# A change to a kernel

A Trainium2 kernel in raw Bass. Each change is traced through the code before it is run; then its result is given, and at the end why.

## The inputs

From the reference program:

~~~python
D_MODEL = 1024
BATCH = 1
SEQ = 1024
DEPTH = 1
D_HEAD = 64
N_HEADS_TOTAL = D_MODEL // D_HEAD
D_MIX = N_HEADS_TOTAL * D_HEAD
N_HEADS_DSA = N_HEADS_TOTAL // 2
N_HEADS_FOX = N_HEADS_TOTAL - N_HEADS_DSA
N_IDX_HEADS = 4
D_IDX = 64
TOP_K_MAX = 256
ROPE_THETA = 500000.0
ROT_DIM = D_HEAD // 4
ROT_DIM_IDX = D_IDX // 4
D_FF = ((8 * D_MODEL // 3 + 255) // 256) * 256
BLOCK_Q_FOX = 128
BLOCK_Q_DSA = 64
N_MOD = 6
RMS_EPS = 1e-6
SPLIT_SIZES = (
    N_HEADS_DSA * D_HEAD,
    N_HEADS_DSA * D_HEAD,
    N_HEADS_DSA * D_HEAD,
    N_IDX_HEADS * D_IDX,
    D_IDX,
    N_IDX_HEADS,
    N_HEADS_FOX * D_HEAD,
    N_HEADS_FOX * D_HEAD,
    N_HEADS_FOX * D_HEAD,
    N_HEADS_FOX,
)
D_IN = int(sum(SPLIT_SIZES))
SPLIT_POINTS = [int(v) for v in np.cumsum(SPLIT_SIZES)[:-1]]
kernel_name = "hymba_dsa_fox_adaln_block"
_drawn_inputs = setup_inputs
def setup_inputs(seed: int = 0) -> dict:
    key = jax.random.key(seed)
    ks = jax.random.split(key, 16)
    f32 = jnp.float32
    nrm = lambda k, shape, s: jax.random.normal(k, shape, f32) * s
    x = jax.random.normal(ks[0], (BATCH, SEQ, D_MODEL), f32)
    c = jax.random.normal(ks[1], (BATCH, D_MODEL), f32)
    offset = jax.random.randint(ks[2], (BATCH, 1), 0, 1024, dtype=jnp.int32)
    positions = (offset + jnp.arange(SEQ, dtype=jnp.int32)[None, :]).astype(jnp.int32)
    return {
        "x": x,
        "c": c,
        "positions": positions,
        "ada_w": nrm(ks[3], (DEPTH, D_MODEL, N_MOD * D_MODEL), 0.5 * D_MODEL ** -0.5),
        "ada_b": nrm(ks[4], (DEPTH, N_MOD * D_MODEL), 0.02),
        "norm_attn_g": 1.0 + nrm(ks[5], (DEPTH, D_MODEL), 0.02),
        "w_in": nrm(ks[6], (DEPTH, D_MODEL, D_IN), D_MODEL ** -0.5),
        "b_forget": 2.0 + nrm(ks[7], (DEPTH, N_HEADS_FOX), 0.5),
        "dsa_norm_g": 1.0 + nrm(ks[8], (DEPTH, N_HEADS_DSA * D_HEAD), 0.02),
        "fox_norm_g": 1.0 + nrm(ks[9], (DEPTH, N_HEADS_FOX * D_HEAD), 0.02),
        "w_out": nrm(ks[10], (DEPTH, D_MIX, D_MODEL), D_MIX ** -0.5),
        "norm_ffn_g": 1.0 + nrm(ks[11], (DEPTH, D_MODEL), 0.02),
        "w_gate": nrm(ks[12], (DEPTH, D_MODEL, D_FF), D_MODEL ** -0.5),
        "w_up": nrm(ks[13], (DEPTH, D_MODEL, D_FF), D_MODEL ** -0.5),
        "w_down": nrm(ks[14], (DEPTH, D_FF, D_MODEL), D_FF ** -0.5),
        "final_norm_g": 1.0 + nrm(ks[15], (D_MODEL,), 0.02),
    }
def setup_inputs(seed=0):
    import zlib
    import numpy as np
    out = dict(_drawn_inputs(seed))
    spreads = {}
    factors = {'norm_attn_g': 4.594,
     'dsa_norm_g': 8.0,
     'fox_norm_g': 8.0,
     'norm_ffn_g': 8.0,
     'final_norm_g': 2.867}
    for name, (base, spread) in spreads.items():
        noise = np.random.default_rng([zlib.crc32(name.encode()), seed]).standard_normal(out[name].shape)
        drawn = base * np.exp(spread * noise) if base else spread * noise
        out[name] = __import__('jax').numpy.asarray(drawn.astype(out[name].dtype))
    for name, factor in factors.items():
        out[name] = (out[name] * factor).astype(out[name].dtype)
    return out
~~~

## The kernel

This version passes the check below. Parts that the changes do not touch are left out, as marked.

~~~python
from contextlib import ExitStack
import numpy as np
import concourse.bass as bass
from concourse import mybir
F32 = mybir.dt.float32
F32R = mybir.dt.float32r
I32 = mybir.dt.int32
ALU = mybir.AluOpType
ACT = mybir.ActivationFunctionType
P = 128
SEQ = 1024
D = 1024
TT = SEQ // P
KT = D // P
# ... lines 15 to 25 left out
BANK = 512
GW = NH * DH
IDXW = IH * DH + DH + IH + NH
COL_IDX = 3 * GW
COL_FOX = COL_IDX + IH * DH + DH + IH
COL_F = COL_FOX + 3 * GW
BIG = 1e30
TINY = 2.0 ** -126
EXPONENTS = [64, 64, 64, 32, 16, 8, 4, 2, 1]
MANTISSA = 23
CHOICE_GROUPS = [(2, 3, 4), (5, 6, 7)]
SOFT = DH ** -0.5
CHUNK_COL = [COL_IDX, COL_FOX, COL_FOX + GW, COL_FOX + 2 * GW, 0, GW, 2 * GW]
NC = len(CHUNK_COL)
PIECES = 4
N_PROJ = NC * PIECES
N_OUT = KT
N_FFN0 = N_PROJ + N_OUT
FIRST_TOPK = TOPK // P
UNITS = 2 * NH * TT
def sel_off(t):
    return P * t * (t + 1) // 2
def proj_order():
    order = [("tile", 0, t) for t in range(TT)]
    order.insert(TT // 2, ("second half",))
# ... lines 51 to 56 stand in the diff
            order.append(("tile", ch, t))
            order += between.get((ch, t), [])
    return order
PROJ_ORDER = proj_order()
RMAGIC = 1.5 * 2.0 ** 23
PI_IN = 3.1415925
INV_FREQ = np.float32(THETA) ** (-np.arange(0, ROT, 2, dtype=np.float32) / ROT)
TWO_PI_A = 6.28125
# ... lines 65 to 78 stand in the diff
def transposes_plan():
    order = [("P", 0, part) for part in range(4)]
    for s in range(UNITS + 2):
        hd, t = divmod(s, TT)
        if s < UNITS and 1 <= t <= 4 and hd + 1 < 2 * NH:
            order.append(("P", hd + 1, t - 1))
        if s in MOD_UNITS:
            order.append(("M", MOD_UNITS.index(s)))
        if s >= 2:
            order += [("T", s - 2, b) for b in range(len(halves(P * ((s - 2) % TT + 1))))]
    return order
def build(nc, x, c, positions, ada_w, ada_b, norm_attn_g, w_in, b_forget, dsa_norm_g, fox_norm_g,
          w_out, norm_ffn_g, w_gate, w_up, w_down, final_norm_g, out):
    x, c, positions, out = x[0], c[0], positions[0], out[0]
    ada_w, ada_b, w_in, w_out = ada_w[0], ada_b[0], w_in[0], w_out[0]
    w_gate, w_up, w_down = w_gate[0], w_up[0], w_down[0]
    qkv = nc.dram_tensor("qkv_scratch", (NC - 1, SEQ, GW), F32, kind="Internal").ap()
    cum_dram = nc.dram_tensor("cum_scratch", (2, NH, SEQ), F32, kind="Internal").ap()
    plan = transposes_plan()
    group_no = {g: n for n, g in enumerate(plan)}
    key_groups = [n for n, g in enumerate(plan) if g[0] == "P" and g[2] >= 2]
    with ExitStack() as ctx:
        def sem(name):
            return ctx.enter_context(nc.semaphore(name))
        def alloc(stack, name, shape, dt=F32):
# ... lines 104 to 114 left out
        cact = alloc(ctx, "cact", [P, KT])
# ... lines 116 to 153 left out
        g1b = at(32, "g1b", [P, D])
        g2b = at(36, "g2b", [P, D])
# ... lines 156 to 160 left out
        mod23 = at(84, "mod23", [P, 2, D])
        adat = at(92, "adat", [P, D])
        marks_d = at(96, "marks_d", [P, 2, SEQ])
        adar = at(96, "adar", [P, 2, D])
# ... lines 165 to 201 left out
        mod_bias_in = sem("mod_bias_in")
        mod_in = [sem(f"mod_in{i}") for i in range(2)]
# ... lines 204 to 227 left out
        pj_ev = sem("pj_ev")
        ir_st = sem("ir_st")
        ix_hi = sem("ix_hi")
        ix_ready = sem("ix_ready")
        ix_pe = sem("ix_pe")
        ix_ev = sem("ix_ev")
        ix_kb = sem("ix_kb")
        sc_pe = sem("sc_pe")
        sc_relu = sem("sc_relu")
        sc_done = sem("sc_done")
        sc_mask = sem("sc_mask")
        tk_st = sem("tk_st")
        marks_free = sem("marks_free")
        tk_done = sem("tk_done")
        fg_v = sem("fg_v")
        fg_a = sem("fg_a")
        cum_pe = sem("cum_pe")
        cum_ev = sem("cum_ev")
        cumT_pe = sem("cumT_pe")
        cumT_ok = sem("cumT_ok")
        rope_d = sem("rope_d")
        qs_hi = sem("qs_hi")
        qs_ready = sem("qs_ready")
        kd_ready = sem("kd_ready")
# ... lines 252 to 258 stand in the diff
        ex_done = sem("ex_done")
        tp_pe = sem("tp_pe")
        tp_ev = sem("tp_ev")
        kb_ev = sem("kb_ev")
        pv_pe = sem("pv_pe")
        rv_ok = sem("rv_ok")
        on_done = sem("on_done")
        wo_in = [sem(f"wo_in{i}") for i in range(2)]
        ysum = sem("ysum")
        md_ev = sem("md_ev")
        ysq = sem("ysq")
        yroot = sem("yroot")
        yrstd = sem("yrstd")
        yn_ok = sem("yn_ok")
        yt_pe = sem("yt_pe")
        yt_act = sem("yt_act")
        yt_hi = sem("yt_hi")
        yt_lo = sem("yt_lo")
        op_pe = sem("op_pe")
        op_mul = sem("op_mul")
        x1_ok = sem("x1_ok")
        h2_root = sem("h2_root")
        h2_sq = sem("h2_sq")
        h2_rstd = sem("h2_rstd")
        h2_xn = sem("h2_xn")
# ... lines 284 to 311 left out
        def _(sp):
            def load_piece(n):
                ch, j = divmod(n, PIECES)
# ... lines 315 to 364 left out
            def load_cum(hd):
                if hd >= 2:
                    sp.wait_ge(qk_pe, TT * (hd - 1))
                sp.dma_start(CK[0:2, hd % 2, :].bitcast(F32), cum_dram[:, hd, :]).then_inc(ckb_in[hd % 2], 16)
                sp.dma_start(CQ[2:4, hd % 2, :].bitcast(F32), cum_dram[:, hd, :]).then_inc(ckb_in[hd % 2], 16)
            for ch in range(1, NC):
                if ch == 5:
                    for i in range(2):
                        sp.wait_ge(stage_out[i], 16 * 3 * TT // 2)
                    sp.wait_ge(sc_pe, IH * (TT - FIRST_TOPK))
                    load_heads(0)
                if ch == 6:
                    sp.wait_ge(strip_ok, 6)
                    sp.wait_ge(cum_out, 16)
                    load_cum(0)
                    load_cum(1)
                for t in range(TT):
                    q = TT * (ch - 1) + t
                    sp.wait_ge(pj_ev, TT * ch + t + 1)
                    sp.dma_start(qkv[ch - 1, t * P:(t + 1) * P, :], stage[:, q % 2, :]).then_inc(stage_out[q % 2], 16)
                    if t < PIECES and ch + 1 < NC:
                        load_piece(PIECES * (ch + 1) + t)
                if ch == 4:
                    sp.wait_ge(cumT_ok, 2)
                    sp.dma_start(cum_dram.rearrange("a h (t p) -> (h t) a p", p=P), cumT[:].bitcast(F32)).then_inc(cum_out, 16)
# ... lines 390 to 396 stand in the diff
            for i in range(2):
                sp.wait_ge(stage_out[i], 16 * (NC - 1) * TT // 2)
            sp.wait_ge(w_ready, N_PROJ)
            sp.wait_ge(pj_pe, NC * TT)
            sp.wait_ge(marks_free, 1)
            load_heads(1)
            sp.wait_ge(md_ms, 3)
            for i, dst in enumerate((g1b[0:1, :], mod23[0:1, 0, :], mod23[0:1, 1, :], g2b[0:1, :])):
                sp.dma_start(dst, ada_b[(2 + i) * D:(3 + i) * D].rearrange("(a n) -> a n", a=1)).then_inc(mod_bias_in, 16)
            n_mod = 0
            for hd in range(MOD_HEADS):
                if 1 <= hd and hd + 1 < NH:
                    load_cum(hd + 1)
                if hd == 5:
                    load_heads(2)
                if hd == 9:
                    load_heads(3)
                while n_mod < min(MOD_PER_HEAD * (hd + 1 - MOD_FIRST), 4 * KT):
                    load_mod(n_mod)
                    n_mod += 1
            for k in range(KT):
# ... lines 418 to 424 stand in the diff
                sp.dma_start(xr[:, t, :], x[t * P:(t + 1) * P, :]).then_inc(xr_in[t], 16)
            for j in range(2):
                src = (w_gate, w_up)[j][:, 0:P].rearrange("(k p) n -> p k n", p=P)
                sp.dma_start(raw2[:, j, :].rearrange("p (k n) -> p k n", k=KT), src).then_inc(raw_in[j], 16)
            for t in range(2, TT):
                sp.wait_ge(h2_pe, 2 * (t - 1))
                sp.dma_start(xr[:, t % 2, :], x[t * P:(t + 1) * P, :]).then_inc(xr_in[t % 2], 16)
            def load_gu(n, j, col):
                sp.wait_ge(w_ready, n - 1)
                src = (w_gate, w_up)[j % 2][:, bass.ds(col, P)].rearrange("(k p) n -> p k n", p=P)
                sp.dma_start(raw2[:, j % 2, :].rearrange("p (k n) -> p k n", k=KT), src).then_inc(raw_in[j % 2], 16)
            def load_down(n, j, row):
                sp.wait_ge(w_ready, n - 1)
                sp.dma_start(raw2[:, j % 2, :], w_down[bass.ds(row, P), :]).then_inc(raw_in[j % 2], 16)
            for j in (2, 3):
                load_gu(N_FFN0 + j, j, P)
            with sp.Fori(1, FI) as i:
                for j in range(4):
                    load_gu(N_FFN0 + 6 * i + j, j, (2 * i + j // 2) * P)
                for j in (4, 5):
                    load_down(N_FFN0 + 6 * i + j, j, (2 * i - 2 + j - 4) * P)
            for j in range(2):
                load_down(N_FFN0 + 6 * FI + j, j, (2 * FI - 2 + j) * P)
            sp.wait_ge(w_ready, N_FFN0 + 6 * FI + 1)
            sp.dma_start(raw2[:, 0, :],
# ... lines 450 to 455 left out
        def _(pool):
# ... lines 457 to 495 left out
            def rotary(g):
                for v in (Qn, Kn):
                    v4 = v[g % 2][:].rearrange("p t (h d) -> p t h d", d=DH)
                    x1, x2 = v4[:, :, :, 0:HALF], v4[:, :, :, HALF:ROT]
                    co = cosT[:].unsqueeze(2).to_broadcast([P, TT, 4, HALF])
                    si = sinT[:].unsqueeze(2).to_broadcast([P, TT, 4, HALF])
                    tm = [adat[:, i * 256:(i + 1) * 256].rearrange("p (t h d) -> p t h d", t=TT, h=4) for i in range(4)]
                    for dst, a, b in ((tm[0], x1, co), (tm[1], x2, si), (tm[2], x2, co), (tm[3], x1, si)):
                        pool.tensor_tensor(dst, a, b, ALU.mult).then_inc(rope_d, 1)
                    steps["rope"] += 4
                    pool.wait_ge(rope_d, steps["rope"])
                    pool.tensor_tensor(x1, tm[0], tm[1], ALU.subtract).then_inc(rope_d, 1)
                    pool.tensor_tensor(x2, tm[2], tm[3], ALU.add).then_inc(rope_d, 1)
                    steps["rope"] += 2
                    pool.wait_ge(rope_d, steps["rope"])
                pool.sem_inc(rotated, 1)
            def prepare(hd):
                g = hd // 4
                pool.wait_ge(qkv_in[g % 2], 48 * (g // 2 + 1))
                cols = slice((hd % 4) * DH, (hd % 4 + 1) * DH)
                q, k = Qn[g % 2][:, :, cols], Kn[g % 2][:, :, cols]
                if hd >= 1:
                    pool.wait_ge(tp_pe, group_no[("P", hd - 1, 3)] + 1)
                pool.tensor_copy(qs[:, :, 0, :].bitcast(F32R), q).then_inc(qs_hi, 1)
                if hd <= NH:
# ... lines 521 to 537 stand in the diff
                    pool.wait_ge(qk_pe, NH * TT)
                elif k in (2, 3):
                    pool.wait_ge(qs_ready, 12)
                    pool.wait_ge(kd_ready, 12)
                elif k == 4:
                    pool.wait_ge(pv_pe, 12 * TT)
                elif k in (5, 6):
                    pool.wait_ge(qs_ready, 16)
                    pool.wait_ge(kd_ready, 16)
                else:
                    pool.wait_ge(tp_pe, group_no[("P", 2 * NH - 1, 3)] + 1)
                split(N_PROJ + k, wo[k][:, 0, :], wo[k][:, 1, :], adar[:, k % 2, :]).then_inc(w_ready, 1)
            pool.wait_ge(cumT_ok, 2)
            prepare(0)
# ... lines 552 to 570 stand in the diff
            def split_ffn(n, j, uses, slot, inc=1):
                pool.wait_ge(raw_in[j % 2], uses)
                pool.sem_inc(w_begin, 1)
                split(n, wf[slot][:, 0, :], wf[slot][:, 1, :], raw2[:, j % 2, :], inc).then_inc(w_ready, inc)
            pool.wait_ge(md_ev, 2)
            pool.wait_ge(ysum, 3 * TT + 1)
            for j in range(4):
                if j == 1:
                    pool.wait_ge(op_pe, 2 * TT)
                split_ffn(N_FFN0 + j, j, raw_base[j % 2] + 16 * (j // 2 + 1), j, 3 if j == 3 else 1)
            with pool.Fori(1, FI) as i:
                for j in range(6):
                    if j < 4:
                        pool.wait_ge(u_pe if j % 2 else g_pe, 4 * (i - 1) + 2 * (j // 2) + 2)
                    elif j == 4:
                        pool.wait_ge(dn_pe, 16 * i)
                    split_ffn(N_FFN0 + 6 * i + j, j, raw_base[j % 2] + 32 + 48 * (i - 1) + 16 * (j // 2 + 1), j)
            for j in range(2):
                pool.wait_ge(u_pe if j else g_pe, 4 * (FI - 1) + 2)
                split_ffn(N_FFN0 + 6 * FI + j, j, raw_base[j % 2] + 32 + 48 * (FI - 1) + 16, j)
        @block.scalar
        def _(act):
            act.wait_ge(small_in, SMALL)
            act.activation(cact[:], ccol[:], ACT.Silu).then_inc(cact_ok, 1)
            act.wait_ge(rope_st, ROPE_STEPS)
            act.activation(sinT[:].rearrange("p t j -> p (t j)"), rp[:, 2, :], ACT.Sin).then_inc(rope_sin, 1)
            act.activation(cosT[:].rearrange("p t j -> p (t j)"), rp[:, 3, :], ACT.Sin).then_inc(rope_sin, 1)
            def first_norm(half):
                tiles = range(half * TT // 2, (half + 1) * TT // 2)
# ... lines 600 to 607 left out
            def first_turned(half):
                for k in range(KT):
                    g = half * KT + k
                    cols = slice(half * BANK, (half + 1) * BANK)
# ... lines 612 to 622 left out
            first_norm(1)
            first_turned(1)
            def evac_tile(ch, t):
                q = TT * ch + t
                act.wait_ge(pj_pe, q + 1)
                if ch == 0:
                    act.mul(idxn[:, t, 0:IH * DH], PS[:, q % 4, 0:IH * DH], SOFT)
                    act.copy(idxn[:, t, IH * DH:IDXW], PS[:, q % 4, IH * DH:IDXW]).then_inc(pj_ev, 1)
                    return
                n = q - TT
                if n >= 2:
                    act.wait_ge(stage_out[n % 2], 16 * (n // 2))
                act.mul(stage[:, n % 2, :], PS[:, q % 4, :], -SOFT if ch in (1, 4) else 1.0).then_inc(pj_ev, 1)
            def evac_item(m):
                for half in range(2):
                    g = 2 * m + half
                    act.wait_ge(ix_pe, g + 1)
                    cols = slice(half * BANK, (half + 1) * BANK)
                    dst = kai[:, cols] if m == 0 else qti[:, m - 1, cols]
                    act.copy(dst, PS[:, 4 + g % 4, :]).then_inc(ix_ev, 1)
            def relu_scores(t):
                n = P * (t + 1)
                for h in range(IH):
                    si = IH * (t - FIRST_TOPK) + h
                    act.wait_ge(sc_pe, si + 1)
# ... lines 648 to 658 stand in the diff
                act.copy(cumT[:, 0, :], PS[0:NH * TT, 5, 0:P]).then_inc(cumT_ok, 1)
            for step in PROJ_ORDER:
                if step[0] == "tile":
                    evac_tile(step[1], step[2])
                elif step[0] == "item":
# ... lines 664 to 669 stand in the diff
                n = group_no[g]
                act.wait_ge(tp_pe, n + 1)
                src = PS[:, 4 + n % 2, :]
                if g[0] == "P":
                    hd, part = g[1], g[2]
                    if hd >= 2:
                        act.wait_ge(qk_pe, TT * (hd - 1))
                    dst = (QT if part < 2 else KA)[:, hd % 2, (part % 2) * BANK:(part % 2 + 1) * BANK]
                    act.copy(dst, src).then_inc(tp_ev, 1)
                elif g[0] == "M":
                    i = g[1]
                    if i < 4:
                        act.copy((g1b, g2b)[i // 2][:, (i % 2) * BANK:(i % 2 + 1) * BANK], src).then_inc(tp_ev, 1)
                    else:
                        act.copy(modc[:], src[:, 0:2 * KT]).then_inc(tp_ev, 1)
                else:
                    u, b = g[1], g[2]
                    w = halves(P * (u % TT + 1))[b][1]
                    if u >= 2 and b == 0:
                        act.wait_ge(pv_pe, u - 1)
                    act.copy(PT[:, u % 2, b * BANK:b * BANK + w], src[:, 0:w]).then_inc(tp_ev, 1)
            def expo(u):
                n = P * (u % TT + 1)
                act.wait_ge(lg_done, u + 1)
                act.activation(LP[:, u % 3, 0:n], LP[:, u % 3, 0:n], ACT.Exp, bias=nmin[:, u:u + 1], scale=-1.0,
# ... lines 695 to 701 left out
            for s in range(UNITS + 2):
                hd, t = divmod(s, TT)
# ... lines 704 to 716 left out
            for g, (k, half) in enumerate(Y_GROUPS):
                cols = slice(half * BANK, (half + 1) * BANK)
# ... lines 719 to 774 left out
        def _(dve):
# ... lines 776 to 784 left out
            for j in range(HALF):
                rope_step(dve.tensor_scalar(ang.rearrange("p (t j) -> p t j", t=TT)[:, :, j], posf[:],
                                            float(INV_FREQ[j]), None, ALU.mult))
            rope_step(dve.tensor_scalar(turns, ang, 1.0 / (2 * np.pi), RMAGIC, ALU.mult, ALU.add))
            rope_step(dve.tensor_scalar(turns, turns, -RMAGIC, None, ALU.add))
            rope_step(dve.scalar_tensor_tensor(out=red, in0=turns, scalar=-TWO_PI_A, in1=ang, op0=ALU.mult, op1=ALU.add))
            rope_step(dve.scalar_tensor_tensor(out=red, in0=turns, scalar=-TWO_PI_B, in1=red, op0=ALU.mult, op1=ALU.add))
            rope_step(dve.scalar_tensor_tensor(out=red, in0=turns, scalar=-TWO_PI_C, in1=red, op0=ALU.mult, op1=ALU.add))
            rope_step(dve.tensor_scalar(red, red, PI_IN, -PI_IN, ALU.min, ALU.max))
            rope_step(dve.tensor_scalar(red2, red, np.pi / 2, None, ALU.add))
            rope_step(dve.tensor_scalar(turns, red2, PI_IN, -2 * np.pi, ALU.is_gt, ALU.mult))
            rope_step(dve.tensor_tensor(red2, red2, turns, ALU.add))
# ... lines 797 to 800 left out
            for k in range(KT):
# ... lines 802 to 804 left out
                dve.scalar_tensor_tensor(out=acc1[:], in0=ada1[:, k % 3, :], scalar=cact[:, k:k + 1], in1=acc1[:],
                                         op0=ALU.mult, op1=ALU.add).then_inc(acc1_ok, 1)
            def x_over_rms(half):
                tiles = range(half * TT // 2, (half + 1) * TT // 2)
                dve.wait_ge(root_ok, half + 1)
                dve.reciprocal(rstd[:, 0, tiles.start:tiles.stop],
                               stat[:, 1, tiles.start:tiles.stop]).then_inc(rstd_ok, 1)
                dve.wait_ge(rstd_ok, half + 1)
                for t in tiles:
                    dve.tensor_scalar(xs[:, t, :], xs[:, t, :], rstd[:, 0, t:t + 1], None, ALU.mult).then_inc(xn_ok, 1)
            def first_lo(half):
                cols = slice(half * BANK, (half + 1) * BANK)
                for k in range(KT):
                    g = half * KT + k
# ... lines 819 to 825 left out
            dve.scalar_tensor_tensor(out=scaleA[:, 0, :], in0=PS[:, 2, KT:2 * KT], scalar=1.0, in1=gains[:, 0, :],
                                     op0=ALU.add, op1=ALU.mult).then_inc(mod1_ok, 1)
# ... lines 828 to 837 left out
            for dst, a, b in ((tm[0], x1, co), (tm[1], x2, si), (tm[2], x2, co), (tm[3], x1, si)):
                dve.tensor_tensor(dst, a, b, ALU.mult).then_inc(ir_st, 1)
            dve.wait_ge(ir_st, 4)
            dve.tensor_tensor(x1, tm[0], tm[1], ALU.subtract).then_inc(ir_st, 1)
            dve.tensor_tensor(x2, tm[2], tm[3], ALU.add).then_inc(ir_st, 1)
            dve.tensor_scalar(iws[:], idxn[:, :, (IH + 1) * DH:(IH + 1) * DH + IH], IH ** -0.5, None,
                              ALU.mult).then_inc(ir_st, 1)
# ... lines 845 to 858 left out
            for half in range(2):
                cols = slice(half * BANK, (half + 1) * BANK)
                dve.wait_ge(ix_ev, half + 1)
                dve.tensor_tensor(kbi[:, cols], PS[:, 4 + half, :], kai[:, cols].bitcast(F32), ALU.subtract).then_inc(ix_kb, 1)
# ... lines 863 to 865 left out
            dve.tensor_tensor(fht[0], idxn[:, :, IDXW - NH:IDXW].rearrange("p t h -> p h t"),
                              bfor[:].unsqueeze(2).to_broadcast([P, NH, TT]), ALU.add).then_inc(fg_v, 1)
            dve.wait_ge(fg_v, 1)
            dve.tensor_scalar(fg[:, 2, :], fg[:, 0, :], 0.0, None, ALU.min).then_inc(fg_v, 1)
            dve.scalar_tensor_tensor(out=fg[:, 1, :], in0=fg[:, 0, :], scalar=-1.0, in1=fg[:, 0, :],
                                     op0=ALU.mult, op1=ALU.min).then_inc(fg_v, 1)
            n_sc = 0
            def score(t):
# ... lines 874 to 876 left out
                for h in range(IH):
# ... lines 878 to 881 left out
                    if h == 0:
                        dve.tensor_scalar(sel[:, o:o + n], v, w, None, ALU.mult).then_inc(sc_done, 1)
                    else:
                        dve.wait_ge(sc_done, n_sc)
                        dve.scalar_tensor_tensor(out=sel[:, o:o + n], in0=v, scalar=w, in1=sel[:, o:o + n],
                                                 op0=ALU.mult, op1=ALU.add).then_inc(sc_done, 1)
# ... lines 888 to 893 left out
            def choose(tiles):
                nonlocal n_tk
                c0, c1 = tiles[0], tiles[-1] + 1
                cnt, goal, cand, step, keep, sign, m, left = (bis[:, i, c0:c1] for i in range(8))
# ... lines 898 to 903 left out
                def count(t, op, limit):
# ... lines 905 to 907 left out
                    dve.tensor_scalar(marks[0][:, n_tk % 2, 0:P * (t + 1)], view(t), limit, 0.0, op, ALU.add,
# ... lines 909 to 918 left out
                dve.tensor_scalar(sign, keep, 2.0, -1.0, ALU.mult, ALU.add).then_inc(tk_st, 1)
                for t in tiles:
                    n = P * (t + 1)
                    dve.tensor_scalar(col(1, t), col(4, t), float(2 * TOPK - n - 1), float(n - TOPK + 1),
                                      ALU.mult, ALU.add).then_inc(tk_st, 1)
                n_tk += 1 + len(tiles)
                last()
                for t in tiles:
                    dve.tensor_scalar(view(t), view(t), col(5, t), None, ALU.mult).then_inc(tk_st, 1)
# ... lines 928 to 937 left out
                dve.tensor_scalar(cand, keep, TINY * 2.0 ** EXPONENTS[0], None, ALU.mult).then_inc(tk_st, 1)
                n_tk += 1
                last()
                for e, following in zip(EXPONENTS, EXPONENTS[1:] + [0]):
# ... lines 942 to 949 left out
                    dve.tensor_scalar(keep, keep, kept - back, back, ALU.mult, ALU.add).then_inc(tk_st, 1)
                    n_tk += 1
                    last()
                    dve.tensor_tensor(cand, cand, keep, ALU.mult).then_inc(tk_st, 1)
                    n_tk += 1
                    last()
                dve.tensor_scalar(step, cand, 0.5, None, ALU.mult).then_inc(tk_st, 1)
                n_tk += 1
                last()
                dve.tensor_tensor(cand, cand, step, ALU.add).then_inc(tk_st, 1)
                n_tk += 1
                last()
                for b in range(MANTISSA):
# ... lines 963 to 970 left out
                    dve.scalar_tensor_tensor(out=keep, in0=keep, scalar=down, in1=step, op0=ALU.add,
                                             op1=ALU.mult).then_inc(tk_st, 1)
                    n_tk += 1
                    last()
                    dve.tensor_tensor(cand, cand, keep, ALU.add).then_inc(tk_st, 1)
                    dve.tensor_scalar(step, step, 0.5, None, ALU.mult).then_inc(tk_st, 1)
                    n_tk += 2
                    last()
                dve.tensor_tensor(m, cand, sign, ALU.mult).then_inc(tk_st, 1)
                n_tk += 1
                for t in tiles:
                    v, n = view(t), P * (t + 1)
                    dve.tensor_scalar(v, v, col(5, t), None, ALU.mult).then_inc(tk_st, 1)
# ... lines 984 to 987 left out
                    dve.tensor_scalar(col(7, t), col(0, t), -1.0, float(TOPK), ALU.mult, ALU.add).then_inc(tk_st, 1)
# ... lines 989 to 992 left out
                    dve.tensor_tensor_scan(marks[0][:, 1, 0:n], marks[0][:, 0, 0:n], marks[0][:, 0, 0:n], 0.0, ALU.add,
# ... lines 994 to 996 left out
                    dve.scalar_tensor_tensor(out=marks[0][:, 0, 0:n], in0=marks[0][:, 1, 0:n], scalar=col(7, t),
                                             in1=marks[0][:, 0, 0:n], op0=ALU.is_gt, op1=ALU.mult).then_inc(tk_st, 1)
# ... lines 999 to 1001 left out
                    dve.scalar_tensor_tensor(out=v, in0=v, scalar=col(6, t), in1=marks[0][:, 0, 0:n], op0=ALU.is_lt,
                                             op1=ALU.add).then_inc(tk_st, 1)
                    n_tk += 1
                    last()
                    dve.tensor_scalar(v, v, BIG, None, ALU.mult).then_inc(tk_done, 1)
# ... lines 1007 to 1020 left out
            for t in range(1, TT):
                dve.wait_ge(fg_v, 4 + t)
                dve.tensor_tensor(pre[:, :, t], pre[:, :, t - 1], fht[3][:, :, t - 1], ALU.add).then_inc(fg_v, 1)
            dve.wait_ge(cumT_pe, 1)
            dve.wait_ge(cumT_ok, 1)
            dve.tensor_tensor(cumT[:, 1, :], PS[0:NH * TT, 5, 0:P], cumT[:, 0, :].bitcast(F32), ALU.subtract).then_inc(cumT_ok, 1)
            advance(CHOICE_EARLY)
            dve.wait_ge(tk_st, n_tk)
            dve.sem_inc(marks_free, 1)
            marks[0] = marks_d
            dve.wait_ge(pj_pe, NC * TT)
            def biased(u):
                hd, t = divmod(u, TT)
                n = P * (t + 1)
                if u >= 3:
                    last = len(halves(P * ((u - 3) % TT + 1))) - 1
                    dve.wait_ge(tp_pe, group_no[("T", u - 3, last)] + 1)
                if hd < NH:
                    dve.wait_ge(strip_ok, 6)
                    bias = strip[:, SEQ - n:]
                else:
                    if t >= FIRST_TOPK:
                        dve.wait_ge(tk_done, t - FIRST_TOPK + 1)
                    bias = sel[:, sel_off(t):sel_off(t + 1)]
                dve.wait_ge(qk_pe, u + 1)
                b = 2 * (u % 2)
# ... lines 1047 to 1052 stand in the diff
                dve.wait_ge(tp_ev, n + 1)
                dve.tensor_tensor(KB[:, hd % 2, cols], PS[:, 4 + n % 2, :], KA[:, hd % 2, cols].bitcast(F32),
                                  ALU.subtract).then_inc(kb_ev, 1)
            def normalise(hd):
                col = GW + hd * DH if hd < NH else (hd - NH) * DH
                units = slice(hd * TT, (hd + 1) * TT)
                dve.wait_ge(pv_pe, (hd + 1) * TT)
                dve.reciprocal(rinv[:, units], sums[:, units]).then_inc(rv_ok, 1)
                dve.wait_ge(rv_ok, hd + 1)
                dve.tensor_tensor(O[:, :, col:col + DH], PS[:, 6 + hd % 2, :].rearrange("p (t d) -> p t d", t=TT),
                                  rinv[:, units].unsqueeze(2).to_broadcast([P, TT, DH]), ALU.mult).then_inc(on_done, 1)
            def twice(hd):
                g = hd // 4
                dve.wait_ge(rotated, g - 1)
                dve.wait_ge(tp_pe, group_no[("P", hd - 1, 3)] + 1)
                k = Kn[g % 2][:, :, (hd % 4) * DH:(hd % 4 + 1) * DH]
                dve.tensor_copy(kd[:], k.unsqueeze(2).to_broadcast([P, TT, 2, DH])).then_inc(kd_ready, 1)
            def square(t, col, width, part):
                if part != (1, 0) or t:
                    dve.wait_ge(ysum, n_sq[0])
                v = O[:, t, col:col + width]
                dve.tensor_tensor_reduce(out=junk[:, 0:width], in0=v, in1=v, scale=1.0, scalar=0.0, op0=ALU.mult,
                                         op1=ALU.add, accum_out=stat[:, part[0], part[1] * TT + t:part[1] * TT + t + 1]
                                         ).then_inc(ysum, 1)
                n_sq[0] += 1
            n_sq = [0]
            def scaled(t, kind):
                v = O[:, t, kind * GW:(kind + 1) * GW]
                r = kind * TT + t
                dve.tensor_scalar(v, v, rstd[:, 1, r:r + 1], None, ALU.mult).then_inc(yn_ok, 1)
            LATE = 2 * DH
            key_lo(0, 2)
            key_lo(0, 3)
            for s in range(UNITS):
                hd, t = divmod(s, TT)
                if t == 0 and NH <= hd < 2 * NH - 1:
                    twice(hd + 1)
                if hd == 10:
                    square(t, GW, GW, (2, 1))
                if hd == 11 and t == 2:
                    dve.wait_ge(yroot, 1)
                    dve.reciprocal(rstd[:, 1, TT:2 * TT], stat[:, 3, TT:2 * TT]).then_inc(yrstd, 1)
                    dve.wait_ge(yrstd, 1)
                if hd == 12:
                    scaled(t, 1)
                if hd == 15:
                    if t == 0:
                        dve.wait_ge(on_done, 2 * NH - 2)
                    square(t, 0, GW - LATE, (2, 0))
                if t in (3, 4) and hd + 1 < 2 * NH:
                    key_lo(hd + 1, t - 1)
# ... lines 1104 to 1109 stand in the diff
            dve.wait_ge(on_done, 2 * NH)
            for t in range(TT):
                square(t, GW - LATE, LATE, (4, 0))
            dve.wait_ge(ysum, n_sq[0])
            dve.tensor_tensor(stat[:, 2, 0:TT], stat[:, 2, 0:TT], stat[:, 4, 0:TT], ALU.add).then_inc(ysum, 1)
            dve.wait_ge(tp_ev, group_no[("M", 4)] + 1)
            dve.tensor_copy(shiftB[:, 1, :], modc[:, 0:KT]).then_inc(md_ev, 1)
            dve.scalar_tensor_tensor(out=scaleA[:, 1, :], in0=modc[:, KT:2 * KT], scalar=1.0, in1=gains[:, 2, :],
                                     op0=ALU.add, op1=ALU.mult).then_inc(md_ev, 1)
            dve.wait_ge(yroot, 2)
            dve.reciprocal(rstd[:, 1, 0:TT], stat[:, 3, 0:TT]).then_inc(yrstd, 1)
            dve.wait_ge(yrstd, 2)
            for t in range(TT):
                scaled(t, 0)
            for g, (k, half) in enumerate(Y_GROUPS):
                cols = slice(half * BANK, (half + 1) * BANK)
                dve.wait_ge(yt_act, g + 1)
                dve.wait_ge(yt_hi, g + 1)
                dve.tensor_tensor(yl[:, k, cols], hf2[:, g % 2, :], yh[:, k, cols].bitcast(F32), ALU.subtract).then_inc(yt_lo, 1)
            dve.wait_ge(md_ev, 2)
            for s in range(TT + 2):
                if s < TT:
                    t = s
                    dve.wait_ge(xr_in[t % 2], 16 * (t // 2 + 1))
                    for nh in range(2):
# ... lines 1135 to 1137 left out
                        dve.tensor_tensor(tmp[:, q % 2, :], PS[:, q % 4, :], g1b[:, cols], ALU.mult).then_inc(op_mul, 1)
                        dve.wait_ge(op_mul, q + 1)
                        dve.tensor_tensor(O[:, t, cols], tmp[:, q % 2, :], xr[:, t % 2, cols], ALU.add).then_inc(x1_ok, 1)
# ... lines 1141 to 1143 left out
                    dve.tensor_scalar(xr[:, t % 2, :], O[:, t, :], rstd[:, 2, t:t + 1], None, ALU.mult).then_inc(h2_xn, 1)
# ... lines 1145 to 1154 left out
            def gated(i, par, first=False):
                for a in range(2):
                    for hf in range(2):
# ... lines 1158 to 1162 left out
                        dve.tensor_tensor(gf[:, hf, :], PS[:, 2 + hf, :], sil[:, hf, :], ALU.mult).then_inc(mul_ok, 1)
# ... lines 1164 to 1169 left out
            def gather(i):
                for r in range(16):
                    q = 16 * i + r
                    t, nh = divmod(r, 2)
                    cols = slice(nh * BANK, (nh + 1) * BANK)
                    dve.wait_ge(dn_pe, 16 + q + 1)
                    dve.tensor_tensor(tmp[:, r % 2, :], PS[:, 4 + r % 4, :], g2b[:, cols], ALU.mult).then_inc(dn_mul, 1)
                    dve.wait_ge(dn_mul, q + 1)
                    dve.tensor_tensor(O[:, t, cols], tmp[:, r % 2, :], O[:, t, cols], ALU.add).then_inc(acc_ok, 1)
# ... lines 1179 to 1186 left out
            for t in range(TT):
# ... lines 1188 to 1190 left out
                dve.scalar_tensor_tensor(out=O[:, t, :], in0=O[:, t, :], scalar=rstd[:, 3, t:t + 1],
                                         in1=raw2[:, 0, :], op0=ALU.mult, op1=ALU.mult).then_inc(fin_ok, 1)
        @block.tensor
        def _(pe):
# ... lines 1195 to 1198 left out
            def turn_x(half):
                for k in range(KT):
                    g = half * KT + k
                    pe.wait_ge(xn_ok, 4 * (half + 1))
                    if g >= 4:
                        pe.wait_ge(nt_act, g - 3)
                    for i in range(4):
                        last = pe.transpose(PS[:, 4 + g % 4, i * P:(i + 1) * P], xs[:, 4 * half + i, k * P:(k + 1) * P],
# ... lines 1207 to 1233 left out
            def item(m):
                for half in range(2):
                    g = 2 * m + half
# ... lines 1237 to 1240 left out
                    for i in range(4):
                        src = ixs[:, m % 2, 4 * half + i, :, :].rearrange("p a d -> p (a d)")
# ... lines 1243 to 1248 left out
                    if si < 2:
                        pe.wait_ge(ix_ev, 2 * (IH + 1))
                        pe.wait_ge(ix_kb, 2)
                    else:
                        pe.wait_ge(sc_done, si - 1)
                    q = qti[:, h, t * P:(t + 1) * P]
                    for b, w in halves(n):
                        dst = PS[:, 4 + 2 * (si % 2) + b // BANK, 0:w]
                        pe.matmul(dst, q, kai[:, b:b + w], start=True, stop=False)
                        last = pe.matmul(dst, q, kbi[:, b:b + w], start=False, stop=True)
                    last.then_inc(sc_pe, 1)
            def cumulative():
                pe.wait_ge(sc_done, IH * (TT - FIRST_TOPK))
                pe.wait_ge(fg_v, 4 + TT)
                pe.matmul(PS[:, 4, 0:NH * TT], tri[:], fg[:, 3, :], start=True, stop=False)
                pe.matmul(PS[:, 4, 0:NH * TT], ones[:], pre[:].rearrange("p h t -> p (h t)"), start=False,
                          stop=True).then_inc(cum_pe, 1)
                pe.wait_ge(cum_ev, 1)
                pe.transpose(PS[0:NH * TT, 5, 0:P], cumq[:], ident[:]).then_inc(cumT_pe, 1)
            for step in PROJ_ORDER:
                if step[0] == "tile":
                    tile(step[1], step[2])
                elif step[0] == "item":
                    item(step[1])
                elif step[0] == "score":
# ... lines 1274 to 1280 stand in the diff
                if n >= 2:
                    pe.wait_ge(tp_ev, n - 1)
                    if n - 2 in key_groups:
                        pe.wait_ge(kb_ev, key_groups.index(n - 2) + 1)
                dst = PS[:, 4 + n % 2, :]
                if g[0] == "M":
                    i = g[1]
                    pe.wait_ge(md_done, 4 * KT)
                    if i < 4:
                        src = (g1b, g2b)[i // 2][:, (i % 2) * BANK:(i % 2 + 1) * BANK]
                        pe.matmul(dst, ones[:], src, start=True, stop=True).then_inc(tp_pe, 1)
                        return
                    for j in range(2 * KT):
                        last = pe.matmul(dst[:, j:j + 1], mod23[:, j // KT, (j % KT) * P:(j % KT + 1) * P], ones[:, 0:1],
                                         start=True, stop=True)
                    last.then_inc(tp_pe, 1)
                    return
                if g[0] == "P":
                    hd, part = g[1], g[2]
                    pe.wait_ge(qs_ready if part < 2 else kd_ready, hd + 1)
                    srcs = [(qs if part < 2 else kd)[:, 4 * (part % 2) + i, :, :].rearrange("p a d -> p (a d)") for i in range(4)]
                else:
                    u, b = g[1], g[2]
                    pe.wait_ge(ex_done, u + 1)
                    first, w = halves(P * (u % TT + 1))[b]
# ... lines 1306 to 1309 left out
            def logits(u):
                hd, t = divmod(u, TT)
# ... lines 1312 to 1326 left out
            def values(u):
                hd, t = divmod(u, TT)
# ... lines 1329 to 1342 left out
            for s in range(UNITS + 3):
                hd, t = divmod(s, TT)
# ... lines 1345 to 1356 left out
            for g, (k, half) in enumerate(Y_GROUPS):
                pe.wait_ge(yn_ok, TT if k >= KT // 2 else TT + 4 * (half + 1))
# ... lines 1359 to 1362 left out
                for i in range(4):
                    last = pe.transpose(PS[:, 4 + g % 4, i * P:(i + 1) * P], O[:, 4 * half + i, k * P:(k + 1) * P], ident[:])
# ... lines 1365 to 1416 left out
            def down(i, par, slot, n_ready):
                pe.wait_ge(gu_ready, 4 * i + 4)
                pe.wait_ge(w_ready, n_ready)
                for r in range(16):
                    q = 16 * i + r
                    t, nh = divmod(r, 2)
# ... lines 1423 to 1455 left out
~~~

## The check

Each version is built for the chip and then run in the instruction-level simulator with its race detector on. The run must end, and the outputs must be finite and agree with the reference within bounds. A version can fail by a data race, a semaphore race, a deadlock, NaN or inf, wrong values, a read of memory that it has not written, or a refusal by the build. The simulator fills memory that was never written with NaN and refuses most reads of bytes that still belong to an earlier tile.

## Change 1, to the kernel above

~~~diff
--- before.py
+++ after.py
@@ -51,6 +51,7 @@
     between = {(1, t): [("item", m) for m in items] for t, items in ((1, (0, 1)), (2, (2,)), (3, (3,)), (4, (4,)))}
     slots = [(1, 5), (1, 7), (2, 1), (2, 3), (2, 5), (2, 7)]
     between.update({slot: [("score", FIRST_TOPK + i)] for i, slot in enumerate(slots)})
+    between[(1, 6)] = [("gates",)]
     between[(3, 1)] = [("forget",)]
     for ch in range(1, NC):
         for t in range(TT):
@@ -65,14 +66,14 @@
 TWO_PI_B = float(np.float32(round((2 * np.pi - 6.28125) * 2 ** 20) / 2 ** 20))
 TWO_PI_C = float(2 * np.pi - 6.28125 - round((2 * np.pi - 6.28125) * 2 ** 20) / 2 ** 20)
 ROPE_STEPS = 19
-CHOICE_LATE = 2
-MOD_FIRST = 4
+CHOICE_LATE = 3
+MOD_FIRST = 5
 MOD_PER_HEAD = 4
 MOD_HEADS = MOD_FIRST - (-4 * KT // MOD_PER_HEAD)
 WO_HEAD = [11, 11, 12, 12, 13, 14, 14, 14]
 Y_GROUPS = [(k, half) for ks in (range(KT // 2, KT), range(KT // 2)) for half in range(2) for k in ks]
 CHOICE_BETWEEN = {4: 12, 5: 11, 6: 10}
-CHOICE_EARLY = 140
+CHOICE_EARLY = 150
 MOD_UNITS = [13 * TT + 5, 13 * TT + 6, 13 * TT + 7, 14 * TT + 5, 14 * TT + 6]
 def halves(n):
     return [(b, min(BANK, n - b)) for b in range(0, n, BANK)]
@@ -252,7 +253,6 @@
         strip_ok = sem("strip_ok")
         rotated = sem("rotated")
         md_ms = sem("md_ms")
-        md_a = sem("md_a")
         md_done = sem("md_done")
         qk_pe = sem("qk_pe")
         lg_done = sem("lg_done")
@@ -390,7 +390,7 @@
             def load_mod(n):
                 i, k = divmod(n, KT)
                 if n >= 2:
-                    sp.wait_ge(md_a, n - 1)
+                    sp.wait_ge(md_done, n - 1)
                 elif n == 0:
                     sp.wait_ge(tk_done, TT - FIRST_TOPK)
                 sp.dma_start(adar[:, n % 2, :], ada_w[k * P:(k + 1) * P, (2 + i) * D:(3 + i) * D]).then_inc(mod_in[n % 2], 16)
@@ -418,7 +418,7 @@
                 if k >= 2:
                     sp.wait_ge(w_ready, N_PROJ + k - 1)
                 else:
-                    sp.wait_ge(md_a, 4 * KT - 1 + k)
+                    sp.wait_ge(md_done, 4 * KT - 1 + k)
                 sp.dma_start(adar[:, k % 2, :], w_out[k * P:(k + 1) * P, :]).then_inc(wo_in[k % 2], 16)
             sp.wait_ge(pv_pe, UNITS)
             for t in range(2):
@@ -521,17 +521,6 @@
                     pool.tensor_copy(kd[:], k.unsqueeze(2).to_broadcast([P, TT, 2, DH])).then_inc(kd_ready, 1)
                 pool.wait_ge(qs_hi, hd + 1)
                 pool.tensor_tensor(qs[:, :, 1, :], q, qs[:, :, 0, :], ALU.subtract).then_inc(qs_ready, 1)
-            sums_of = [g1b[:], mod23[:, 0, :], mod23[:, 1, :], g2b[:]]
-            def modulation(n):
-                i, k = divmod(n, KT)
-                if n == 0:
-                    pool.wait_ge(mod_bias_in, 64)
-                pool.wait_ge(mod_in[n % 2], 16 * (n // 2 + 1))
-                if n >= 1:
-                    pool.wait_ge(md_done, n)
-                pool.tensor_scalar(adat[:], adar[:, n % 2, :], cact[:, k:k + 1], 1.0, ALU.mult, ALU.mult).then_inc(md_a, 1)
-                pool.wait_ge(md_a, n + 1)
-                pool.tensor_tensor(sums_of[i], sums_of[i], adat[:], ALU.add).then_inc(md_done, 1)
             def split_out(k):
                 pool.wait_ge(wo_in[k % 2], 16 * (k // 2 + 1))
                 if k < 2:
@@ -552,19 +541,13 @@
             pool.wait_ge(pj_pe, NC * TT)
             for dst in (g1b, g2b, mod23):
                 pool.memset(dst[:], 0.0).then_inc(md_ms, 1)
-            n_mod = 0
             for hd in range(2 * NH):
                 if hd + 1 < 2 * NH:
                     if hd + 1 in (8, 12):
                         g = (hd + 1) // 4
                         pool.wait_ge(qkv_in[g % 2], 96)
-                        if n_mod:
-                            pool.wait_ge(md_done, n_mod)
                         rotary(g)
                     prepare(hd + 1)
-                while n_mod < min(MOD_PER_HEAD * (hd + 1 - MOD_FIRST), 4 * KT):
-                    modulation(n_mod)
-                    n_mod += 1
                 for k in range(KT):
                     if WO_HEAD[k] == hd:
                         split_out(k)
@@ -648,11 +631,12 @@
                     b = 4 + 2 * (si % 2)
                     v = PS[:, b:b + 2, :].rearrange("p a b -> p (a b)")[:, 0:n]
                     act.activation(v, v, ACT.Relu).then_inc(sc_relu, 1)
-            def forget():
+            def gates():
                 act.wait_ge(fg_v, 3)
                 act.activation(fg[:, 1, :], fg[:, 1, :], ACT.Exp).then_inc(fg_a, 1)
                 act.wait_ge(fg_a, 1)
                 act.activation(fg[:, 1, :], fg[:, 1, :], ACT.Ln, bias=1.0).then_inc(fg_a, 1)
+            def forget():
                 act.wait_ge(cum_pe, 1)
                 act.copy(cumq[:], PS[:, 4, 0:NH * TT]).then_inc(cum_ev, 1)
                 act.wait_ge(cumT_pe, 1)
@@ -664,6 +648,8 @@
                     evac_item(step[1])
                 elif step[0] == "score":
                     relu_scores(step[1])
+                elif step[0] == "gates":
+                    gates()
                 elif step[0] == "forget":
                     forget()
             def evac_group(g):
@@ -1047,6 +1033,16 @@
                 v = PS[:, b:b + 2, :].rearrange("p a b -> p (a b)")[:, 0:n]
                 dve.tensor_tensor_reduce(out=LP[:, u % 3, 0:n], in0=v, in1=bias, scale=1.0, scalar=3e38,
                                          op0=ALU.add, op1=ALU.min, accum_out=nmin[:, u:u + 1]).then_inc(lg_done, 1)
+            sums_of = [g1b[:], mod23[:, 0, :], mod23[:, 1, :], g2b[:]]
+            def modulation(n):
+                i, k = divmod(n, KT)
+                if n == 0:
+                    dve.wait_ge(mod_bias_in, 64)
+                dve.wait_ge(mod_in[n % 2], 16 * (n // 2 + 1))
+                if n >= 1:
+                    dve.wait_ge(md_done, n)
+                dve.scalar_tensor_tensor(out=sums_of[i], in0=adar[:, n % 2, :], scalar=cact[:, k:k + 1], in1=sums_of[i],
+                                         op0=ALU.mult, op1=ALU.add).then_inc(md_done, 1)
             def key_lo(hd, part):
                 n = group_no[("P", hd, part)]
                 cols = slice((part % 2) * BANK, (part % 2 + 1) * BANK)
@@ -1104,6 +1100,8 @@
                 biased(s)
                 if t == 3 and hd >= 1:
                     normalise(hd - 1)
+                if MOD_FIRST <= hd < MOD_HEADS and t % 2:
+                    modulation(MOD_PER_HEAD * (hd - MOD_FIRST) + t // 2)
                 if hd < NH and t >= 2:
                     advance(CHOICE_LATE)
             normalise(2 * NH - 1)
@@ -1274,7 +1272,7 @@
                     index_scores(step[1])
                 elif step[0] == "forget":
                     cumulative()
-                else:
+                elif step[0] == "second half":
                     turn_x(1)
             def turn(g):
                 n = group_no[g]
~~~

### Trace

1. Hunks in order.
 - `between[(1, 6)] = [("gates",)]`: a new entry in `PROJ_ORDER`.
 - Constants: `CHOICE_LATE` 2→3, `MOD_FIRST` 4→5 (hence `MOD_HEADS` 12→13), `CHOICE_EARLY` 140→150. `WO_HEAD` and `MOD_UNITS` stand in the hunk as context, unchanged.
 - Semaphore `md_a` is removed.
 - SP: `load_mod` and the first two `w_out` loads wait on `md_done` in place of `md_a` (buffer `adar`).
 - Pool: `modulation` is removed, with its loop and the `md_done` wait before `rotary` (`adat`, `g1b`, `mod23`, `g2b`).
 - ACT: `forget` is split into `gates` (`fg[:,1]`, `fg_v`, `fg_a`) and the rest; the dispatcher gains a branch.
 - DVE: `modulation` is a fused `scalar_tensor_tensor`, called inside the unit loop for `MOD_FIRST <= hd < MOD_HEADS and t % 2`.
 - PE: the `else` becomes `elif step[0] == "second half"`.

2. Gates. Could ACT block on `act.wait_ge(fg_v, 3)` after tile (1,6)? DVE issues its first three `fg_v` increments before it defines and runs `score`. ACT's `relu_scores(2)` comes earlier, after (1,5). Its third head waits `sc_pe` 3, and PE gives that only after `sc_done` reaches 1 (`pe.wait_ge(sc_done, si - 1)` with si=2). So DVE has already passed the `fg_v` lines by then. Exp reads `fg[:,1]` after the third increment, and Ln waits `fg_a` 1. On PE, a "gates" step matches no branch, so it does not fall into `turn_x(1)`. This hunk closes.

3. Choice pacing. `advance` and the generator's yields are in omitted lines, so the exact position at which `marks[0] = marks_d` takes effect cannot be counted. What is printed: DVE waits `tk_st` for `n_tk` before the swap. The late total grows from 8·6·2=96 to 8·6·3=144 calls, and the early total grows by 10, so the choice ends sooner. `adar` shares offset 96 with `marks_d`, and `load_mod(0)` waits `tk_done` 6 before writing there. Nothing printed fails.

4. New DVE instruction. `out=sums_of[i], in0=adar[:, n % 2, :], scalar=cact[:, k:k + 1], in1=sums_of[i]` has two SBUF inputs and an SBUF scalar, all starting at partition 0, so the quadrant hazard of the Trainium skill's VectorE page does not arise. The same page warns that same-engine read-after-write needs a semaphore; `dve.wait_ge(md_done, n)` supplies it. Initial contents: Pool's memsets raise `md_ms` to 3, SP waits for that and loads four biases (4·16=64), and DVE waits `mod_bias_in` 64. `cact` was already a scalar of DVE's `acc1` work. Legal and ordered.

5. `adar` reuse. `load_mod(n)` waits `md_done` n-1: n=2 needs modulation 0 done, n=31 needs modulation 29 done. That is the right slot each time. `w_out` k=0 waits 31, so modulation 30, the last reader of slot 0, is done; k=1 waits 32. `rotary` still uses `adat`, which DVE's modulation no longer touches, so the dropped wait leaves no pair open.

6. Modulation schedule on DVE. n = 4·(hd−5) + t//2 for t=1,3,5,7.
 - First: hd=5, t=1 (unit 41) is n=0.
 - Middle: hd=9, t=1 is n=16.
 - Last: hd=12, t=1,3,5,7 (units 97, 99, 101, 103) are n=28, 29, 30, 31.

 SP's loop runs hd 0..12 and loads four per head from hd=5 to 12, total 32. At hd=6 `load_cum(7)` waits `qk_pe` 48, while modulation 4 comes after `biased(49)`, which itself needs `qk_pe` 50; no knot there. The M groups start at s=109, after unit 103, so `pe.wait_ge(md_done, 4 * KT)` alone is met.

7. Who waits for the late modulations? `md_done` reaches 31 only when modulation 30 completes, after `biased(101)`. Then SP loads `w_out` k=0 and raises `wo_in[0]`. Pool's `split_out(0)` opens with `pool.wait_ge(wo_in[k % 2], 16 * (k // 2 + 1))`. With `WO_HEAD[0] = 11`, Pool runs `split_out(0)` and `split_out(1)` in iteration hd=11, right after `prepare(12)`. In the old code Pool had itself executed modulations 28..31 just before, in that same iteration, so nothing from the unit stream was needed there. Now Pool stops in iteration 11 until DVE has passed unit 101. Does DVE's progress need something Pool does afterwards?

8. Pool's next action after `split_out(1)` is iteration hd=12: `prepare(13)`, which gives the 14th `qs_ready` increment. While Pool is blocked, `prepare(0)`..`prepare(12)` have given 13.

 In `transposes_plan`, s=97 is hd=12, t=1, so the order holds `("P", 13, 0)` there. PE's `turn` for it does `pe.wait_ge(qs_ready if part < 2 else kd_ready, hd + 1)`, that is `qs_ready >= 14`. PE blocks.

9. Could DVE still reach unit 101 while PE is blocked there? PE's placement of `logits` inside its loop is left out, so `qk_pe` alone would not settle it. `biased` does settle it: for u>=3 it waits `tp_pe` for `group_no[("T", u - 3, last)] + 1`. For u=100 that is the last group of unit 97, which the plan appends at s=99, after `("P", 13, 0)` at s=97. Groups share one counter and one order (`act.wait_ge(tp_pe, n + 1)`, banks `4 + n % 2`, `tp_ev >= n - 1`), so `tp_pe` cannot reach that number while PE waits on `("P", 13, 0)`. DVE halts no later than `biased(100)`, having completed at most modulations 28 and 29 (`md_done` = 30).

 The cycle: Pool `split_out(0)` ← `wo_in[0]` ← SP at `md_done >= 31` ← DVE modulation 30 at unit 101 ← `tp_pe` past `("P", 13, 0)` ← `qs_ready >= 14` ← Pool `prepare(13)`, which sits behind `split_out(0)`. Every link is an in-order instruction stream or a printed wait.

10. Is there an escape? `wo_in[0]` is raised in the printed code only by the `w_out` load, and `md_done` only by DVE. `prepare(13)` cannot be hoisted, since raw instruction streams keep program order. `UNITS` is 128 by `2 * NH * TT` with eight heads per kind, and `TT` is 8, so the unit numbers stand. The delay from 4 to 5 in `MOD_FIRST`, with the move onto the unit loop, pushes modulation 30 from Pool's hd=11 iteration to DVE's hd=12, while `WO_HEAD` still starts at 11.

11. Weighing. The gates split, the fused operand, the `adar` reuse and the bias ordering all close on printed lines. The choice pacing is partly unseen but shows no fault. The cycle of steps 7 to 9 is certain on every schedule and needs no particular timing. Four engines are expected to stop around unit 97 to 100, with the kernel never ending. The forecast is a deadlock.

Verdict before the run: it deadlocks (chance of passing: 3 in 100).

### Result

The version deadlocked.

~~~text
DeadlockException: Deadlock detected!
simulate(): machine quiescent with 13 timeline(s) still parked — deadlock:
  Core 0: PE waits for PL, PL waits for SP, SP waits for DVE, DVE waits for PE.
  The program has branches, so an instruction said to be still to come may never run.
  Core 0: PE is stuck at I-9157 (Matmult, kernel.py:1306): qs_ready (Sem172) is 13 and must be >= 14. PL I-764 (TensorTensor, kernel.py:523) would add 1, but comes 8 instructions after I-751, where PL is stuck; 2 more instructions would add to it.
  Core 0: PL is stuck at I-751 (EventSemaphore, just before kernel.py:475): wo_in0 (Sem187) is 0 and must be >= 16. SP I-357 (DMACopy, kernel.py:422) would add 16, but comes 1 instruction after I-355, where SP is stuck; 3 more instructions would add to it.
  Core 0: SP is stuck at I-355 (DMACopy, kernel.py:396): md_done (Sem177) is 29 and must be >= 30. DVE I-4460 (TensorScalarPtr, kernel.py:1044) would add 1, but comes 11 instructions after I-4445, where DVE is stuck; 2 more instructions would add to it.
  Core 0: DVE is stuck at I-4445 (EventSemaphore, just before kernel.py:1034): tp_pe (Sem181) is 194 and must be >= 197. PE I-9160 (Matmult, kernel.py:1306) would add 1, but comes 3 in
~~~

## Trying a fix

Steps 7 to 9 found this fault. The message puts DVE at `biased(98)`, `tp_pe` 194 of 197, and SP at `load_mod(31)`, `md_done` 29 of 30. `prepare(13)` must precede `split_out(0)`, so the first two `WO_HEAD` entries become 12, keeping the modulation schedule.

~~~diff
--- before.py
+++ after.py
@@ -71,5 +71,5 @@
 MOD_PER_HEAD = 4
 MOD_HEADS = MOD_FIRST - (-4 * KT // MOD_PER_HEAD)
-WO_HEAD = [11, 11, 12, 12, 13, 14, 14, 14]
+WO_HEAD = [12, 12, 12, 12, 13, 14, 14, 14]
 Y_GROUPS = [(k, half) for ks in (range(KT // 2, KT), range(KT // 2)) for half in range(2) for k in ks]
 CHOICE_BETWEEN = {4: 12, 5: 11, 6: 10}
~~~

`prepare(13)` now raises `qs_ready` to 14 before Pool waits for `wo_in[0]`. DVE can then pass units 101 and 103, which release both `w_out` loads, while `("P", 14, 0)` first stands at s=105. The `qs_ready` and `kd_ready` waits of splits 2 and 3 are met by then, and their `w_out` loads follow splits 0 and 1. Left-out `logits` and `values` lines, or a race in the moved modulation that the deadlock hid, remain the risk; they weigh little against a closed cycle. Chance of passing: 90 in 100.

The patched version passed the check.

The run confirms that the cycle is gone; the patched version was not run on a chip. The patch cures the fault: `prepare(13)` now stands before the first split, and unit 103, which gives the last modulation, needs no group of head 14. It gives up the place of splits 0 and 1 in Pool's iteration 11, where the passing kernel had them; with modulations 30 and 31 at units 101 and 103, their loads cannot arrive during head 11. The modulation on DVE stays. No run tested the other hunks alone.

## Why change 1 failed

The rule is the code's own: in-order streams and printed waits. A chip would hang too: the Trainium skill's hang-debugging page lists an unsatisfiable set of semaphore waits as a cause. In the passing kernel Pool itself ran modulations 28 to 31 in iteration 11, before the splits, so the count that SP's `w_out` loads waited for came from Pool and not from DVE.

The trace in hindsight. The forecast was right. Steps 7 to 9 decided it.

Step 7 is false in "nothing from the unit stream was needed there": `split_out` for `k < 2` waits `qk_pe` at `NH * TT`, 64, which unit 63 meets long before.

Step 3 is false in "144 calls": `advance(CHOICE_LATE)` is called 48 times, with argument 3 in place of 2. Its conclusion that the choice ends sooner rests on the left-out body of `advance`.

Step 9's bound, `biased(100)` with `md_done` at 30, holds but is loose: DVE already stops at `biased(98)`. SP also stops one load before the `md_done` 31 wait that the step lists.

The left-out `logits` placement did not matter: DVE waits on `tp_pe`, which `biased` waits for before `qk_pe`.

To carry over. When work moves from one engine's stream to another's, follow its completion count to every engine that waits for it, directly or through a load, and check that none of them has, behind that wait in program order, something the new producer needs to reach that count.
